# A change to a kernel

A Trainium2 kernel in raw Bass. Each change is traced through the code before it is run; then its result is given, and at the end why.

## The inputs

From the reference program:

~~~python
D_MODEL = 1024
BATCH = 1
SEQ = 256
DEPTH = 1
HEAD_DIM = 64
A_GROUPS = 4
A_WIDTH = A_GROUPS * HEAD_DIM
CHUNK = 128
B_HEADS = 6
B_WIDTH = B_HEADS * HEAD_DIM
DIL_PAIRS = ((128, 1), (512, 4), (2048, 16))
C_HEADS_PER_GROUP = 2
C_GROUPS = len(DIL_PAIRS)
C_HEADS = C_GROUPS * C_HEADS_PER_GROUP
C_WIDTH = C_HEADS * HEAD_DIM
C_DILATIONS = tuple(d for (w, d) in DIL_PAIRS for _ in range(C_HEADS_PER_GROUP))
N_OFFSETS = DIL_PAIRS[0][0] // DIL_PAIRS[0][1] + 1
MIX_WIDTH = A_WIDTH + B_WIDTH + C_WIDTH
IN_WIDTH = 2 * A_WIDTH + 3 * B_WIDTH + 3 * C_WIDTH
Q_BLOCK = 128
D_FF = 2816
CONV_WIDTH = 3
ROPE_THETA = 10000.0
EPS = 1e-6
N_MOD = 6
DEPTH_2 = 2
GRID_W = 64
N_HEADS = 16
N_KV_HEADS = 4
HEAD_DIM_2 = D_MODEL // N_HEADS
GROUP = N_HEADS // N_KV_HEADS
ATTN_QKV = N_HEADS * HEAD_DIM_2 + 2 * N_KV_HEADS * HEAD_DIM_2
GLA_HEADS = 4
GLA_DK = D_MODEL // 2 // GLA_HEADS
GLA_DV = D_MODEL // GLA_HEADS
GLA_QK = GLA_HEADS * GLA_DK
GLA_V = GLA_HEADS * GLA_DV
def setup_inputs(seed=0):
    out = dict(first_inputs(seed))
    for name, value in second_inputs(seed + 1).items():
        if name != "x":
            out[name + "_2"] = value
    return out
def setup_inputs(seed=0):
    import zlib
    import numpy as np
    out = dict(_drawn_inputs(seed))
    spreads = {}
    factors = {'g_sgu': 3.627,
     'conv_b': 2.971,
     'attn_q_norm_2': 8.0,
     'attn_k_norm_2': 6.744,
     'gla_b_gate_2': 3.091,
     'gla_out_norm_2': 3.114}
    for name, (base, spread) in spreads.items():
        noise = np.random.default_rng([zlib.crc32(name.encode()), seed]).standard_normal(out[name].shape)
        drawn = base * np.exp(spread * noise) if base else spread * noise
        out[name] = __import__('jax').numpy.asarray(drawn.astype(out[name].dtype))
    for name, factor in factors.items():
        out[name] = (out[name] * factor).astype(out[name].dtype)
    return out
~~~

## The kernel

This version passes the check below. Parts that the changes do not touch are left out, as marked.

~~~python
from contextlib import ExitStack
import numpy as np
import concourse.bass as bass
from concourse import mybir
ALU = mybir.AluOpType
ACT = mybir.ActivationFunctionType
AX = mybir.AxisListType
F32 = mybir.dt.float32
F32R = mybir.dt.float32r
P = 128
D = 1024
S = 256
KT = D // P
# ... lines 14 to 20 left out
CHUNK = KT * S
RAW_SLOTS = 4
SPLIT_SLOTS = 3
SP3 = 3 * P
ADA_BANK = 7
IN_BANKS = range(3)
MAGIC = 12582912.0
TWO_PI = (6.28125, 0.0019350051879882812, 3.0199159819e-07)
PI_BELOW = 3.1415925
# ... lines 30 to 35 stand in the diff
GLA = [12, 0, 1, 2, 3, 4, 5, 6, 7, 8, 9, 10, 11]
CONST_W = {
    "ident": P, "ones": P, "inv_freq": 1, "eps": 1, "one": 1, "ada_pick": 2, "ada_all": 1, "rope_swap": P, "tail": P, "tail_all": P, "before": P, "window": 3 * SP3, "upto": P,
    "axial_cos": S, "axial_sin": S, "head_mean": P,
    "head_pick": 2, "after": S, "twice": S, "scan_fwd": S, "scan_bwd": S,
# ... lines 41 to 48 left out
ROWS = [
    {"c": 8},
    {"b_ada": 48, "g_mix": 8, "g_ffn": 8, "g_final": 8, "g_sgu": 2},
# ... lines 52 to 87 left out
    out["after"], out["twice"] = np.tile(k > q, (1, TT)), np.tile(1.0 + (k == q), (1, TT))
# ... lines 89 to 97 left out
def weight_stream():
    ada = [("ada", p, q) for p in range(2, 6) for q in range(4)]
# ... lines 100 to 118 left out
STREAM = weight_stream()
LOAD_OF = {key: n for n, key in enumerate(STREAM)}
SPLITS = [key for key in STREAM if key[0] != "ada"]
SPLIT_OF = {key: n for n, key in enumerate(SPLITS)}
def schedule():
    ada = [("ada", p, q) for p in range(2, 6) for q in range(4)]
    s = [("setup",), ("ada", 1, 0), ("ada", 1, 1), ("turn_x",), ("rows", 1), ("ada", 1, 2), ("root", 0), ("ada", 1, 3),
         ("quarters", 0), ("mod", 1), ("gains", 0), ("total", 0), ("shift", 0), ("normed", 0), ("round", 0),
         ("shift", 1), ("round_low", 0), ("mod", 0, 0), ("first", 0), ("shift", 2), ("in_part", 0), ("shift", 3), ("in_part", 1),
         ("mod", 0, 1), ("first", 1), ("in_part", 2), ("in_part", 3)]
    extra = {0: [("angles",)], 1: [("rope", 0), ("rope", 1)], 2: [("rope", 2), ("rope", 3)], 3: [("rope", 4), ("rope", 5), ("w_sp",)],
# ... lines 130 to 135 left out
             10: [("stick_b", 4), ("stick_b", 5), ("win_c", 0), ("win_c", 1), ("split", 1, 0), ("split", 1, 1),
                  ("stick_c", 0), ("win_c", 2), ("win_c", 3), ("win_d", 0), ("stick_c", 1), ("split", 1, 2),
                  ("win_c", 4), ("win_c", 5), ("win_d", 1), ("split", 1, 3), ("stick_c", 2), ("mod", 3),
                  ("win_d", 2), ("split", 1, 4), ("split", 1, 5), ("split", 1, 6), ("split", 1, 7)]}
    extra[5].append(("mod", 2))
    for n in range(11):
# ... lines 142 to 148 stand in the diff
        s += [("ff_up", i)] if i < FF_STEPS else []
        s += [("mod", 5), ("gains", 3)] if i == 1 else []
        s += [("down", "down", i - 1)] if i > 0 else []
    s += [("add_down", "down"), ("unscaled", 3)] + [("squares", 2, n) for n in range(4)]
# ... lines 153 to 202 left out
def build(nc, a, out, known):
    marks, banks, counts, sems = {}, {}, {}, {}
    ctx = ExitStack()
    with ctx:
# ... lines 207 to 212 left out
        def mark(name, *event, by=1):
            counts[name] = counts.get(name, 0) + by
            assert (name, *event) not in marks, (name, event)
            marks[(name, *event)] = (name, counts[name])
            return sem(name), by
# ... lines 218 to 220 left out
        def at(*event):
            name, value = (event[0], 1) if known is None else known[0][event]
            return sem(name), value
        raw = sb("raw", [P, RAW_SLOTS, CHUNK])
# ... lines 225 to 229 left out
        mod = sb("mod", [P, 48])
        gain = sb("gain", [P, 4, KT])
        c_rep = sb("c_rep", [P, KT, 32])
        ada = sb("ada", [P, 2, D])
# ... lines 234 to 253 left out
        def cst(name):
            o, w = CONST_AT[name]
            return const[:, o:o + w]
        def col(name, i=0, n=1):
            return cols[:, COL_AT[name] + i:COL_AT[name] + i + n]
# ... lines 259 to 266 left out
        def take(pe, *job):
            if job[0] == "in":
                b = IN_BANKS[ring["chunks"] % len(IN_BANKS)]
                ring["chunks"] += 1
            else:
                b = ring["set"][ring["n"] % len(ring["set"])]
                ring["n"] += 1
            if b in ring["last"]:
                pe.wait_ge(*evacuated(*ring["last"][b]))
            ring["last"][b] = job
            banks[job] = b
            return psum[b]
        def bank(*job):
            return psum[0 if known is None else known[1][job]]
# ... lines 281 to 321 left out
        def wview(buf, slot, kt):
            return buf[:, slot, :].rearrange("p (k c) -> p k c", k=kt)
# ... lines 324 to 331 left out
        def landed(n):
            return at(f"raw_landed{n % RAW_SLOTS}", n)
        block = ctx.enter_context(nc.Block())
        @block.sync
        def _(sp):
# ... lines 337 to 394 left out
            def load_const(part):
                o, n = CONST_PARTS[part]
                sp.dma_start(const[:, o:o + n], a["const"][:, o:o + n]).then_inc(*mark(f"{part}_landed", 0, by=16))
            def load_rest():
                sp.dma_start(pos_i[:, :], a["positions"].broadcast_to([P, S])).then_inc(*mark("pos_landed", 0, by=16))
                load_const("rope_const")
            def load_mixers():
                load_const("more_const")
                sp.dma_start(w_sp_r, a["w_sp"][0].rearrange("g t s -> t g s")).then_inc(*mark("w_sp_landed", 0, by=16))
            def load_b_sp():
                for g in range(4):
                    sp.dma_start(b_sp_b[64 * (g % 2):64 * (g % 2) + 64, g // 2, :],
                                 a["b_sp"][0, g:g + 1, :].broadcast_to([64, P])).then_inc(*mark("b_sp_landed", g, by=16))
            between = {LOAD_OF[("ada", 1, 3)]: lambda: load_rows(1), LOAD_OF[("in", 1)] + 1: load_rest, LOAD_OF[("in", 2)] + 1: load_mixers,
                       LOAD_OF[("in", 3)]: lambda: load_rows(2), LOAD_OF[("in", 3)] + 1: lambda: load_rows(3),
                       LOAD_OF[("in", 4)]: lambda: load_rows(4), LOAD_OF[("in", 5)]: load_b_sp,
                       LOAD_OF[("gate", 4)]: lambda: load_const("late_const")}
            load_rows(0)
            load_const("const")
            for n, key in enumerate(STREAM):
                if n in between:
                    between[n]()
# ... lines 417 to 423 stand in the diff
                if key[0] == "wo":
                    t, c0 = key[1] // 2, 512 * (key[1] % 2)
                    w = a["attn_w_o_2"][0][:, c0:c0 + 512].rearrange("(t e j p) c -> t e p j c", t=2, e=2, j=4)
                    for e in range(2):
                        event = (n,) if e else (n, "part", e)
                        sp.dma_start(wview(raw, slot, 4)[HD * e:HD * e + HD, :, :], w[t, e])\
# ... lines 430 to 432 left out
                for j, (c0, src) in enumerate(parts):
                    dst = wview(raw, slot, kt)[:, :, c0:c0 + src.shape[2]]
                    event = (n,) if j == len(parts) - 1 else (n, "part", j)
                    sp.dma_start(dst, src).then_inc(*mark(f"raw_landed{slot}", *event, by=16))
            for t in range(TT):
                sp.wait_ge(*at("y_right", t))
                sp.dma_start(out[0, t * P:(t + 1) * P, 512:D], y_rows[:, t, 512:D])\
                    .then_inc(*mark("out_landed", t, by=16))
            sp.wait_ge(*at("out_landed", TT - 1))
            sp.wait_ge(*at("out_left_landed", TT - 1))
        @block.scalar
        def _(act):
            done = {"hi": 0}
            def weights_upto(n):
                while done["hi"] <= min(n, len(SPLITS) - 1):
                    m = done["hi"]
                    r = LOAD_OF[SPLITS[m]]
                    act.wait_ge(*landed(r))
                    if m >= SPLIT_SLOTS:
                        act.wait_ge(*at("chunk_used", m - SPLIT_SLOTS))
                    act.activation(chunk(w_hi, m % SPLIT_SLOTS, SPLITS[m]), chunk_raw(r % RAW_SLOTS, SPLITS[m]),
                                   ACT.Copy).then_inc(*mark("w_hi", m))
# ... lines 455 to 457 left out
            def high(idx, k, src, func=ACT.Copy, **kw):
# ... lines 459 to 469 left out
                act.activation(tiles(idx, k)[0], src, func, **kw).then_inc(*mark("high", idx, k))
# ... lines 471 to 481 left out
            def quarters(i):
                act.wait_ge(*at("job", "quarter", i))
                n = 2 if i == 2 else 1
                act.activation(work[:, 0:n, :].rearrange("p n s -> p (n s)"), bank("quarter", i)[:, 0:n * S], ACT.Copy)\
                    .then_inc(*mark("act_read", "quarter", i))
# ... lines 487 to 498 left out
            def total(i):
                act.wait_ge(*at("job", "sum", i))
                act.activation(rstd[:, :], bank("sum", i)[:, 0:S], ACT.Ln, scale=1.0 / (32 * D), bias=cst("eps"))\
                    .then_inc(*mark("act_read", "sum", i))
                act.wait_ge(*at("act_read", "sum", i))
                act.activation(rstd[:, :], rstd[:, :], ACT.Exp, scale=-0.5).then_inc(*mark("rstd", i))
            def copy(job, dst, func=ACT.Copy, **kw):
                act.wait_ge(*at("job", *job))
                act.activation(dst, bank(*job)[:, 0:S], func, **kw).then_inc(*mark("act_read", *job))
            def setup():
                act.dma_start(x_rows, a["x"][0].rearrange("(t p) c -> p t c", p=P)).then_inc(*mark("x_landed", 0, by=16))
                act.wait_ge(*at("cols", 0))
                act.activation(c_rep[:, :, :], col("c", 0, KT).rearrange("p (k o) -> p k o", o=1).broadcast_to([P, KT, 32]),
# ... lines 512 to 518 stand in the diff
                    act.activation(ada[:, p % 2, 0:512], bank("ada", p)[:, :], ACT.Copy).then_inc(*mark("act_read", "ada", p))
            def shift(c):
                if c % 2 == 1:
                    act.wait_ge(*at("ada_added", 0, c))
# ... lines 523 to 528 stand in the diff
                    act.activation(x_t[:, 2 * j:2 * j + 2, :], bank("x", j)[:, :].rearrange("p (k s) -> p k s", k=2),
                                   ACT.Copy).then_inc(*mark("act_read", "x", j))
                    for k in (2 * j, 2 * j + 1):
                        same(("x_new", 0, k), ("act_read", "x", j))
            def angles():
# ... lines 534 to 536 left out
            def root(i):
# ... lines 538 to 542 left out
            def round_first(n):
                weights_upto(n)
            def first(c):
                act.wait_ge(*at("dve_read", "mod", 0, c))
                for k in range(4 * c, 4 * c + 4):
                    act.wait_ge(*at("normed", 0, k))
                    high(0, k, y_t[:, k, :], ACT.Identity, bias=mod[:, k:k + 1])
            def scaled(i):
                for k in range(KT):
                    act.wait_ge(*at("normed", i, k))
# ... lines 553 to 584 left out
            def stick_a(h):
# ... lines 586 to 590 left out
                act.activation(stick(h), stick(h), ACT.Ln, bias=cst("one")).then_inc(*mark("stick_act", h, 2))
            def stick_b(h):
                act.wait_ge(*at("stick_tail", h))
                act.activation(stick(h), bank("stick", h)[:, 0:SP3], ACT.Exp).then_inc(*mark("act_read", "stick", h))
# ... lines 595 to 605 left out
            def win_c(h):
                act.wait_ge(*at("job", "win_t", h))
                act.activation(win_pt(h), bank("win_t", h)[:, 0:SP3], ACT.Copy).then_inc(*mark("act_read", "win_t", h))
            def project(kind, n):
                ahead((kind, n))
            def ff_up(i):
                if i == 1:
                    act.wait_ge(*at("ada_added", 5, 3))
# ... lines 614 to 650 left out
            def q_a(t):
# ... lines 652 to 660 left out
                act.activation(q_sq[:, t % 2, :], bank(*job)[:, 0:S], ACT.Square).then_inc(*mark("act_read", *job))
# ... lines 662 to 664 left out
            def k_b(t):
                act.wait_ge(*at("job", "k_mean", t))
                act.activation(k_rms[:, t, :], bank("k_mean", t)[:, 0:S], ACT.Ln, bias=cst("eps"))\
                    .then_inc(*mark("act_read", "k_mean", t))
                act.wait_ge(*at("act_read", "k_mean", t))
# ... lines 670 to 680 left out
            def att_exps(t):
# ... lines 682 to 684 left out
                for n in range(2):
                    for q in range(TT):
                        j = TT * n + q
                        act.activation(att_p[:, 2 * (t % 2) + n, q, :], bank("att", t, n)[:, q * S:(q + 1) * S], ACT.Exp,
                                       scale=q_mean[:, q, 2 * t + n:2 * t + n + 1], bias=pair_small(t, 1)[:, j:j + 1],
                                       accum_out=pair_small(t, 2)[:, j:j + 1])\
                            .then_inc(*(mark("act_read", "att", t, n) if q else mark("att_exp", t, n)))
            def att_b(t):
                for n in range(2):
# ... lines 694 to 696 left out
                    act.activation(att_pt[:, 2 * (t % 2) + n, :, :],
                                   bank("att_t", t, n)[:, :].rearrange("p (k s) -> p k s", k=TT), ACT.Copy)\
                        .then_inc(*mark("act_read", "att_t", t, n))
# ... lines 700 to 703 left out
            def mlp_up(layer, i, m=0):
# ... lines 705 to 723 left out
            def gla(n, m=0):
# ... lines 725 to 731 left out
            def silu(j):
                act.wait_ge(*at("dve_read", "gla", 9 + j // 2, j % 2))
                act.activation(gr[:, j, :], gr[:, j, :], ACT.Silu).then_inc(*mark("gla_gate", j))
            def gate(h):
# ... lines 736 to 738 left out
                for n in range(2):
                    act.activation(work[:, n, :], bank("logit", h)[:, n * S:(n + 1) * S], ACT.Abs,
                                   bias=col("b_gate", 4 * n + h)).then_inc(*mark("gate_abs", h, n))
# ... lines 742 to 744 left out
                act.activation(work[:, 0:2, :], work[:, 0:2, :], ACT.Ln, bias=cst("one")).then_inc(*mark("gate_ln", h))
# ... lines 746 to 751 left out
            def mix(h):
# ... lines 753 to 755 left out
                act.activation(pair[:, h % 2, :, :], bank("pair_fwd", h)[:, :].rearrange("p (t s) -> p t s", t=TT),
                               ACT.Copy).then_inc(*mark("act_read", "pair_fwd", h))
# ... lines 758 to 764 left out
            def head_root(h):
# ... lines 766 to 768 left out
                act.activation(work[:, h, :], bank("gla_sum", h)[:, 0:S], ACT.Ln, scale=1.0 / S, bias=cst("eps"))\
                    .then_inc(*mark("act_read", "gla_sum", h))
                act.wait_ge(*at("act_read", "gla_sum", h))
# ... lines 772 to 774 left out
            def finish():
                act.wait_ge(*at("w_lo", len(SPLITS) - 1))
                for t in range(TT):
# ... lines 778 to 789 left out
                        .then_inc(*mark("last_rstd", t))
                    act.wait_ge(*at("last_rstd", t))
                    act.wait_ge(*at("weighted", t, 0))
                    act.activation(y_rows[:, t, 0:512], weighted[:, t, 0:512], ACT.Identity, scale=small[:, 72 + t:73 + t])\
                        .then_inc(*mark("y_left", t))
# ... lines 795 to 801 stand in the diff
                     "project": project, "heads_out": heads_out, "ff_up": ff_up, "down": down, "qkv": qkv, "q_a": q_a,
                     "sums": sums, "k_a": k_a, "k_b": k_b, "values": values, "q_scale": q_scale, "att_exps": att_exps, "att_b": att_b,
                     "att_y": att_y, "mlp_up": mlp_up, "mlp_act": mlp_act, "gla": gla, "gla_in": gla_in, "gate": gate, "mix": mix,
                     "mixed": mixed, "down_rows": down_rows, "head_root": head_root, "finish": finish}
            for step in schedule():
                if step[0] in steps:
                    steps[step[0]](*step[1:])
        @block.vector
        def _(dve):
            done = {"lo": 0}
            def weights_lo_upto(n):
                while done["lo"] <= min(n, len(SPLITS) - 1):
                    m = done["lo"]
                    key = SPLITS[m]
                    r = LOAD_OF[key]
                    dve.wait_ge(*landed(r))
# ... lines 818 to 835 left out
            def gla(n, m=0):
                if m == 0:
                    ahead(("gla", n))
            def mlp_up(layer, i, m=0):
# ... lines 840 to 854 left out
            def sums():
# ... lines 856 to 859 left out
                dve.tensor_tensor(spare[:, 1, :], spare[:, 0, :], rstd[:, :], ALU.add).then_inc(*mark("log_both", 0))
# ... lines 861 to 883 left out
            def setup():
                columns(0)
            def angles():
# ... lines 887 to 896 left out
                dve.tensor_scalar(angle[:, 5, :], angle[:, 5, :], -MAGIC, None, ALU.add).then_inc(*mark("reduce", 3))
# ... lines 898 to 910 left out
            def mask_w_sp():
                dve.wait_ge(*at("more_const_landed", 0))
                for g in range(4):
                    dve.wait_ge(*at("job", "w_sp", 0))
                    dve.tensor_tensor(w_sp_t[:, g, :], bank("w_sp", 0)[:, g * P:(g + 1) * P], cst("upto"), ALU.mult)\
                        .then_inc(*(mark("dve_read", "w_sp", 0) if g == 3 else mark("w_sp_masked", g)))
            def modulation(p, q=None):
                if q is not None:
                    dve.wait_ge(*at("job", "mod", 0, q))
                    dve.tensor_tensor(mod[:, 4 * q:4 * q + 4], bank("mod", 0, q)[:, 0:4], col("b_ada", 4 * q, 4), ALU.add)\
                        .then_inc(*mark("dve_read", "mod", 0, q))
                    return
                dve.wait_ge(*at("job", "mod", p))
                sums = mod[:, KT * p:KT * p + KT].rearrange("p (h b) -> p b h", h=2)
                bias = col("b_ada", KT * p, KT).rearrange("p (h b) -> p b h", h=2)
                if p == 1:
                    dve.wait_ge(*at("cols", 1))
# ... lines 928 to 937 stand in the diff
                    dve.scalar_tensor_tensor(out=gain[:, 0, :], in0=mod[:, 8:16], scalar=1.0, in1=col("g_mix", 0, KT),
                                             op0=ALU.add, op1=ALU.mult).then_inc(*mark("gains", 0))
                elif n == 1:
                    dve.wait_ge(*at("dve_read", "mod", 2))
                    dve.tensor_scalar(gain[:, 2, :], mod[:, 16:24], 1.0, None, ALU.add).then_inc(*mark("gains", 1))
                elif n == 2:
                    dve.wait_ge(*at("dve_read", "mod", 4))
                    dve.scalar_tensor_tensor(out=gain[:, 1, :], in0=mod[:, 32:40], scalar=1.0,
                                             in1=col("g_ffn", 0, KT), op0=ALU.add, op1=ALU.mult)\
                        .then_inc(*mark("gains", 2))
                else:
                    dve.wait_ge(*at("dve_read", "mod", 5))
                    dve.tensor_scalar(gain[:, 3, :], mod[:, 40:48], 1.0, None, ALU.add).then_inc(*mark("gains", 3))
                    dve.wait_ge(*at("gains", 3))
            def normed(i, k):
                dve.scalar_tensor_tensor(out=y_t[:, k, :], in0=x_t[:, k, :], scalar=gain[:, i, k:k + 1],
                                         in1=rstd[:, :], op0=ALU.mult, op1=ALU.mult).then_inc(*mark("normed", i, k))
            def all_normed(i):
                dve.wait_ge(*at("rstd", i))
                dve.wait_ge(*at("gains", 2 * i))
                for k in range(KT):
                    normed(i, k)
            def round_low(n):
# ... lines 961 to 966 left out
            def first(c):
                for k in range(4 * c, 4 * c + 4):
                    low_of_scaled(0, k)
            def scaled(i):
                dve.wait_ge(*at("rstd", i))
                dve.wait_ge(*at("gains", 2 * i))
# ... lines 973 to 977 left out
            def rope(t):
                dve.wait_ge(*at("job", "rope", t))
# ... lines 980 to 986 left out
                dve.tensor_tensor(work[:, 1, :], bank("rope", t)[:, 0:S], angle[:, 0, :], ALU.mult)\
                    .then_inc(*mark("dve_read", "rope", t))
                dve.wait_ge(*at("dve_read", "rope", t))
                dst = cq_t[:, t, :] if t < 3 else ck_t[:, t - 3, :]
                dve.tensor_tensor(dst, work[:, 0, :], work[:, 1, :], ALU.add).then_inc(*mark("roped", t, 2))
            def v_norm():
                dve.wait_ge(*at("act_read", "in", IN_V, 1))
# ... lines 994 to 1003 left out
            def gate_mix():
                dve.wait_ge(*at("b_sp_landed", 3))
                for m in range(2):
                    dve.wait_ge(*at("job", "gated", m))
                    if m == 0:
                        dve.wait_ge(*at("low", 0, KT - 1))
                        dve.wait_ge(*at("act_read", "in", IN_U, 1))
                    dve.scalar_tensor_tensor(out=blocks3(work[:, 4 + m, :]), in0=blocks3(bank("gated", m)[:, 0:S]),
                                             scalar=col("g_sgu", m),
                                             in1=b_sp_b[:, m:m + 1, :].broadcast_to([P, TT, P]),
                                             op0=ALU.mult, op1=ALU.add).then_inc(*mark("dve_read", "gated", m))
# ... lines 1015 to 1021 left out
            def stick_a(h):
                dve.wait_ge(*at("stick_act", h, 2))
                dve.scalar_tensor_tensor(out=stick(h), in0=bank("stick", h)[:, 0:SP3], scalar=0.0, in1=stick(h),
                                         op0=ALU.max, op1=ALU.add).then_inc(*mark("stick_soft", h))
                dve.wait_ge(*at("stick_soft", h))
                dve.tensor_tensor(diag(stick(h)), diag(stick(h)), before(), ALU.mult).then_inc(*mark("stick_masked", h))
            def stick_b(h):
                dve.wait_ge(*at("act_read", "stick", h))
# ... lines 1030 to 1077 left out
            def project(kind, n):
                i = NEXT_NORM[kind]
                ahead((kind, n), 2 if n >= 2 else 1)
                for m in range(2):
                    k = 2 * n + m
                    dve.wait_ge(*at("job", kind, n, m))
                    if kind == "out":
                        if k == 0:
                            dve.wait_ge(*at("gains", 1))
# ... lines 1087 to 1124 left out
            def mlp_act(layer, i):
                if (layer, i) == (0, 1):
                    dve.memset(ada[:, 0, :], 0.0).then_inc(*mark("w_gate_zero", 0))
# ... lines 1128 to 1164 left out
            def turn(dst, src, *event):
# ... lines 1166 to 1171 left out
                dve.stream_shuffle(swapped, src, AXIAL_PAIRS).then_inc(*mark("turn_swapped", *event))
                dve.tensor_tensor(own, src, both("axial_cos"), ALU.mult).then_inc(*mark("turn_cos", *event))
# ... lines 1174 to 1177 left out
                dve.tensor_tensor(dst, own, swapped, ALU.add).then_inc(*mark(*event))
# ... lines 1179 to 1205 left out
            def att_a(t):
                if t >= 2:
                    dve.wait_ge(*at("act_read", "att", t - 2, 1))
# ... lines 1209 to 1219 left out
            def att_scale(t):
                dve.wait_ge(*at("act_read", "att", t, 1))
# ... lines 1222 to 1255 left out
            def gate(h):
# ... lines 1257 to 1270 left out
                dve.tensor_tensor_scan(work[:, 5, ::-1], cst("scan_bwd")[:, ::-1], work[:, 3, ::-1], 0.0,
                                       ALU.mult, ALU.add).then_inc(*mark("gate_sum", h, 1))
# ... lines 1273 to 1279 left out
            def keys(h):
                dve.wait_ge(*at("decay", h, 1))
                dve.wait_ge(*at("dve_read", "gla", 4, 1))
# ... lines 1283 to 1299 left out
            def mix(h):
                dst = pair[:, h % 2, :, :].rearrange("p t s -> p (t s)").rearrange("p (n c) -> p n c", c=P)[:, 0:4:3, :]
                dve.wait_ge(*at("act_read", "pair_fwd", h))
# ... lines 1303 to 1306 left out
                dve.tensor_tensor(dst, dst, blocks3(cst("twice")), ALU.mult).then_inc(*mark("paired", h))
# ... lines 1308 to 1322 left out
            def finish():
                dve.wait_ge(*at("g_last_landed", 0))
                for t in range(TT):
                    for half in range(2):
                        r = slice(512 * half, 512 * half + 512)
                        dve.wait_ge(*at("last_square", t, half))
                        if half == 0:
                            dve.tensor_scalar(small[:, 68 + t:69 + t], small[:, 64 + t:65 + t], 1.0 / D, EPS, ALU.mult, ALU.add)\
                                .then_inc(*mark("last_bias", t))
                        dve.tensor_tensor(weighted[:, t, r], sum_rows(t, half)[:, :], g_last[:, r], ALU.mult)\
                            .then_inc(*mark("weighted", t, half))
                    dve.wait_ge(*at("weighted", t, 1))
                    dve.wait_ge(*at("last_rstd", t))
# ... lines 1336 to 1342 stand in the diff
                     "project": project, "ff_up": ff_up, "mlp_act": mlp_act, "add_down": add_down, "q_b": q_b, "q_turn": q_turn,
                     "k_a": k_a, "k_b": k_b, "k_c": k_c, "att_a": att_a, "att_scale": att_scale,
                     "att_y": att_y, "gla_in": gla_in, "gate": gate, "keys": keys, "mix": mix,
                     "mixed": mixed, "head_norm": head_norm, "head_gate": head_gate, "down_rows": down_rows, "finish": finish}
            for step in schedule():
                if step[0] in steps:
                    steps[step[0]](*step[1:])
        @block.tensor
        def _(pe):
            seen = set()
            first_sums = []
            def operand(idx, k):
                if (idx, k) not in seen:
                    seen.add((idx, k))
# ... lines 1357 to 1420 left out
            def setup():
                pe.wait_ge(*at("const_landed", 0))
                turn_rows(0)
            def turn_x():
                pe.wait_ge(*at("x_landed", 0))
                for j in range(4):
                    dst = take(pe, "x", j)
                    for kk in range(2):
                        for t in range(TT):
                            k = 2 * j + kk
                            ins = pe.transpose(dst[:, kk * S + t * P:kk * S + t * P + P],
                                               x_rows[:, t, k * P:k * P + P], cst("ident"))
                    ins.then_inc(*mark("job", "x", j))
            def turn_w_sp():
                pe.wait_ge(*at("w_sp_landed", 0))
                dst = take(pe, "w_sp", 0)
                for g in range(4):
# ... lines 1438 to 1443 stand in the diff
                    if ADA_BANK in ring["last"]:
                        pe.wait_ge(*evacuated(*ring["last"][ADA_BANK]))
                    ring["last"][ADA_BANK] = ("ada", p)
                    banks[("ada", p)] = ADA_BANK
                    pe.wait_ge(*at("c_act", 0))
                pe.wait_ge(*landed(r))
                src = wview(raw, r % RAW_SLOTS, 2)
                for kk in range(2):
                    for half in range(2):
                        g = 32 * (2 * kk + half)
                        ins = pe.matmul(dst[g:g + 32, :], c_rep[:, 2 * q + kk, :], src[:, kk, 512 * half:512 * half + 512],
                                        start=(q == 0), stop=(q == 3), skip_group_check=True)
                ins.then_inc(*mark("ada_added", p, q))
            def shift(c):
                r, half = LOAD_OF[("ada", 0, c)], c // 2
                dst = psum[ADA_BANK]
                if c % 2 == 0:
                    pe.wait_ge(*(at("act_read", "ada", 1) if c == 0 else at("act_read", "ada", 0, 0)))
                    ring["last"][ADA_BANK] = ("ada", 0, half)
                    banks[("ada", 0, half)] = ADA_BANK
                pe.wait_ge(*landed(r))
                src = wview(raw, r % RAW_SLOTS, 4)
                for k in range(4):
                    ins = pe.matmul(dst[32 * k:32 * k + 32, :], c_rep[:, 4 * (c % 2) + k, :], src[:, k, :], start=(c % 2 == 0),
                                    stop=(c % 2 == 1), skip_group_check=True)
                ins.then_inc(*mark("ada_added", 0, c))
            def modulation(p, q=None):
                if q is not None:
                    pe.wait_ge(*at("act_read", "ada", 0, q))
                    dst = take(pe, "mod", 0, q)
                    for b in range(4):
                        ins = pe.matmul(dst[:, b:b + 1], ada[:, 0, 512 * q + b * P:512 * q + (b + 1) * P], cst("ada_all"),
# ... lines 1476 to 1490 stand in the diff
                def low_part(m, tiles):
                    for k in tiles:
                        ins = crossed(first_sums[m], wview(w_lo, slot, KT)[:, k, m * P:m * P + P], h_hi[:, k, :], k == KT - 1)
                    return ins
                if c == 0:
                    first_sums.extend(take(pe, *key, m)[:, 0:S] for m in range(2))
# ... lines 1497 to 1500 left out
                for k in (2 * c, 2 * c + 1):
                    operand(0, k)
                    for m in range(2):
                        high_by_both(first_sums[m], wview(w_hi, slot, KT)[:, k, m * P:m * P + P],
# ... lines 1505 to 1513 left out
            def rope(t):
                if t == 0:
                    pe.wait_ge(*at("rope_const_landed", 0))
                pe.wait_ge(*at("act_read", "in", t // 2, t % 2))
                pe.matmul(take(pe, "rope", t)[:, 0:S], cst("rope_swap"), cqk[:, t, :], start=True, stop=True)\
                    .then_inc(*mark("job", "rope", t))
# ... lines 1520 to 1530 left out
            def stick_a(h):
                if h % 2:
                    return
                pe.wait_ge(*at("act_read", "in", 5, 1))
# ... lines 1535 to 1560 left out
            def stick_c(m):
                dst = take(pe, "stick_o", m)
                pe.wait_ge(*at("stick_weight", 2 * m + 1))
                pe.wait_ge(*at("act_read", "in", 10, 1))
# ... lines 1565 to 1585 left out
            def win_d(m):
                dst = take(pe, "win_o", m)
                pe.wait_ge(*at("act_read", "win_t", 2 * m + 1))
                values_out(dst, m, 6 * HD, (win_pt(2 * m), win_pt(2 * m + 1))).then_inc(*mark("job", "win_o", m))
            def project(kind, n):
# ... lines 1591 to 1617 left out
            def mlp_up(layer, i, m=None):
# ... lines 1619 to 1714 left out
            def heads_out(q, half):
# ... lines 1716 to 1719 left out
                def high_part(o):
                    b = 4 + o // 2
                    first = q < 2 and half == 0 and o % 2 == 0
# ... lines 1723 to 1779 left out
            def sums():
                pe.wait_ge(*at("act_read", "quarter", 2))
                dst = take(pe, "sum", 2)
                for n in range(2):
                    ins = pe.matmul(dst[:, n * S:(n + 1) * S], cst("ones"), work[:, n, :], start=True, stop=True,
                                    skip_group_check=True)
                ins.then_inc(*mark("job", "sum", 2))
            def total(i):
                if i not in (4, 6):
                    factor(i)
            def factor(i):
                pe.wait_ge(*at("act_read", "quarter", i))
# ... lines 1792 to 1794 left out
            def r_cols(i):
                pe.wait_ge(*(at("rstd_both", 3) if i == 3 else at("rstd", i)))
                dst, src = take(pe, "r_cols", i), (rstd_x if i == 3 else rstd)
# ... lines 1798 to 1801 left out
            def q_b(c):
                dst = take(pe, "q_mean", c)
                for e in range(2):
                    t = 2 * c + e
                    pe.wait_ge(*at("act_read", "qkv", 2 + t // 2, t % 2))
# ... lines 1807 to 1833 left out
            def att_o(t):
                pe.wait_ge(*at("act_read", "att_t", t, 1))
                pe.wait_ge(*at("act_read", "qkv", V_CHUNK, 1))
                dst = take(pe, "att_o", t)
                for n in range(2):
                    g = 2 * (t // 4) + n
                    for k in range(TT):
                        ins = pe.matmul(dst[HD * n:HD * n + HD, 0:S], v2[:, k, g * HD:g * HD + HD],
                                        att_pt[:, 2 * (t % 2) + n, k, :], start=(k == 0), stop=(k == TT - 1),
                                        skip_group_check=True)
                ins.then_inc(*mark("job", "att_o", t))
            def gla(n, m=None):
# ... lines 1846 to 1848 left out
                    feature_tile(6, ("gla", n), m)
# ... lines 1850 to 1852 left out
                    project_chunk(6, ("gla", n), token_tile if 5 <= n < 9 else feature_tile)
            def logits(pair_of):
                if pair_of == 0:
                    pe.wait_ge(*at("w_gate_landed", 3, 1))
                    pe.wait_ge(*at("dve_read", "gla", 0, 0))
# ... lines 1858 to 1866 left out
            def mix(h):
# ... lines 1868 to 1874 left out
                for t in range(TT):
                    ins = pe.matmul(bwd[:, t * P:t * P + P], ke[:, h, 1, t * P:t * P + P],
                                    qe[:, h, 1, t * P:t * P + P], start=True, stop=True, skip_group_check=True)
                ins.then_inc(*mark("job", "pair_bwd", h))
            def mixed(h):
                pe.wait_ge(*at("paired", h))
                pe.wait_ge(*at("act_read", "gla", 8, 1))
                for m in range(2):
                    dst = take(pe, "gla_o", h, m)
# ... lines 1884 to 1886 left out
                    ins.then_inc(*mark("job", "gla_o", h, m))
            def head_sum(h):
                dst = take(pe, "gla_sum", h)[:, 0:S]
                for m in range(2):
                    pe.wait_ge(*at("gla_square", h, m))
# ... lines 1892 to 1898 stand in the diff
                     "mlp_up": mlp_up, "down": down, "reserve": reserve, "heads_out": heads_out, "add_down": add_down,
                     "qkv": qkv, "q_b": q_b, "k_b": k_b,
                     "sums": sums, "quarters": quarters, "total": total, "r_cols": r_cols, "att_a": att_a, "att_b": att_b, "att_o": att_o,
                     "gla": gla, "logits": logits, "mix": mix, "mixed": mixed, "head_sum": head_sum,
                     "down_rows": down_rows, "x_rows": x_into_sums}
            for step in schedule():
                if step[0] in steps:
                    steps[step[0]](*step[1:])
    return marks, banks
_INS = ['x', 'c', 'positions', 'w_ada', 'b_ada', 'g_mix', 'w_in', 'g_sgu', 'w_sp', 'b_sp', 'w_out', 'g_ffn', 'w_up',
# ... lines 1909 to 1925 left out
~~~

## The check

Each version is built for the chip and then run in the instruction-level simulator with its race detector on. The run must end, and the outputs must be finite and agree with the reference within bounds. A version can fail by a data race, a semaphore race, a deadlock, NaN or inf, wrong values, a read of memory that it has not written, or a refusal by the build. The simulator fills memory that was never written with NaN and refuses most reads of bytes that still belong to an earlier tile. The race detector takes semaphore waits and drains, with what follows from them, as order. Queue order serves between TensorE's matmuls and transposes, except in the row-tile case below; on another engine it does not order a compute instruction's write after an earlier compute instruction's read, whatever the distance. It also counts as data races, when nothing orders them, two engines on one PSUM bank and 32-partition quadrant, reads included; two matmuls from different row tiles of one tiling mode into one bank and quadrant; and two Pool instructions in which different Q7 cores both read or both write the same 16 partitions, the cores being counted from each operand's start partition. A wait on an engine's compute instruction covers its earlier compute instructions. Most reads of SBUF or PSUM bytes last written under another tensor's name are refused, padding included.

## Change 1, to the kernel above

~~~diff
--- before.py
+++ after.py
@@ -30,6 +30,7 @@
 IN_COLS = [1664, 1920, 2176, 512, 768, 1024, 0, 256, 1280, (1536, 2432), 2560]
 IN_U, IN_V = 6, 7
 ADA_BESIDE = [0, 1, 1, 2, 1, 1, 1, 1, 2, 1, 1]
+ON_DVE = (4,)
 K_CHUNK, V_CHUNK = 0, 1
 EARLY = 2
 AXIAL_PAIRS = [(lane + 16) % 32 for lane in range(32)]
@@ -142,7 +143,7 @@
         s.append(("in", n))
         s += [ada.pop(0) for _ in range(ADA_BESIDE[n])]
         s += extra.get(n, [])
-    s += [("gains", 1), ("project", "out", 0), ("project", "out", 1), ("project", "out", 2), ("mod", 4),
+    s += [("gains", 1), ("project", "out", 0), ("fold", 4), ("project", "out", 1), ("project", "out", 2), ("mod", 4),
           ("project", "out", 3), ("gains", 2), ("ada", 5, 0), ("root", 1), ("quarters", 1), ("ada", 5, 1), ("total", 1), ("ada", 5, 2),
           ("scaled", 1), ("ada", 5, 3)]
     for i in range(FF_STEPS + 1):
@@ -417,7 +418,7 @@
                 if n >= RAW_SLOTS:
                     old = STREAM[n - RAW_SLOTS]
                     if old[0] == "ada":
-                        sp.wait_ge(*at("ada_added", *old[1:]))
+                        sp.wait_ge(*at("ada_scaled" if old[1] in ON_DVE else "ada_added", *old[1:]))
                     else:
                         sp.wait_ge(*at("w_lo", SPLIT_OF[old]))
                 slot = n % RAW_SLOTS
@@ -512,7 +513,7 @@
                                ACT.Silu).then_inc(*mark("c_act", 0))
                 act.preload_act_table_set("natural_log_exp_and_others")
             def ada_sums(p, q):
-                if q == 3:
+                if q == 3 and p not in ON_DVE:
                     act.wait_ge(*at("ada_added", p, 3))
                     if p > 1:
                         act.wait_ge(*(at("job", "mod", 0, 1) if p == 2 else at("job", "mod", p - 2)))
@@ -523,6 +524,9 @@
                     o = 512 * (c // 2)
                     act.activation(ada[:, 0, o:o + 512], bank("ada", 0, c // 2)[:, :], ACT.Copy)\
                         .then_inc(*mark("act_read", "ada", 0, c // 2))
+            def fold(p):
+                act.wait_ge(*at("job", "fold", p))
+                act.activation(ada[:, p % 2, 0:S], bank("fold", p)[:, 0:S], ACT.Copy).then_inc(*mark("act_read", "fold", p))
             def turn_x():
                 for j in range(4):
                     act.wait_ge(*at("job", "x", j))
@@ -795,7 +799,7 @@
                     act.wait_ge(*at("y_left", t))
                     act.dma_start(out[0, t * P:(t + 1) * P, 0:512], y_rows[:, t, 0:512])\
                         .then_inc(*mark("out_left_landed", t, by=16))
-            steps = {"setup": setup, "ada": ada_sums, "turn_x": turn_x, "angles": angles, "root": root, "round": round_first, "shift": shift, "first": first, "scaled": scaled,
+            steps = {"setup": setup, "ada": ada_sums, "fold": fold, "turn_x": turn_x, "angles": angles, "root": root, "round": round_first, "shift": shift, "first": first, "scaled": scaled,
                      "split": split, "silu": silu, "unscaled": unscaled,
                      "squares": squares, "quarters": quarters, "total": total, "in": take_in, "v_norm": v_norm,
                      "stick_a": stick_a, "stick_b": stick_b, "win_a": win_a, "win_b": win_b, "win_c": win_c,
@@ -928,10 +932,33 @@
                     dve.tensor_tensor(sums, bank("mod", p)[:, 0:KT].rearrange("p (b h) -> p b h", h=2), bias, ALU.add)\
                         .then_inc(*mark("dve_read", "mod", p))
                     return
+                if p in ON_DVE:
+                    folded = bank("mod", p)[:, 0:S:32].rearrange("p (b g) -> p g b", g=4)
+                    dve.tensor_tensor(mod[:, KT * p:KT * p + KT].rearrange("p (g b) -> p g b", b=2), folded,
+                                      col("b_ada", KT * p, KT).rearrange("p (g b) -> p g b", b=2), ALU.add)\
+                        .then_inc(*mark("dve_read", "mod", p))
+                    return
                 groups = bank("mod", p)[:, 0:512:32].rearrange("p (b k h) -> p b h k", k=2, h=2)
                 dve.tensor_reduce(sums, groups, AX.X, ALU.add).then_inc(*mark("mod_summed", p))
                 dve.wait_ge(*at("mod_summed", p))
                 dve.tensor_tensor(sums, sums, bias, ALU.add).then_inc(*mark("dve_read", "mod", p))
+            def ada_step(p, q):
+                if p not in ON_DVE:
+                    return
+                r, total = LOAD_OF[("ada", p, q)], ada[:, p % 2, :]
+                dve.wait_ge(*landed(r))
+                if q == 0:
+                    dve.wait_ge(*at("c_act", 0))
+                    dve.wait_ge(*at("job", "mod", p - 2))
+                for kk in range(2):
+                    k, src = 2 * q + kk, wview(raw, r % RAW_SLOTS, 2)[:, kk, :]
+                    if k == 0:
+                        ins = dve.tensor_scalar(total, src, c_rep[:, 0, 0:1], None, ALU.mult)
+                    else:
+                        dve.wait_ge(*(at("ada_scaled", p, q - 1) if kk == 0 else at("ada_half", p, q)))
+                        ins = dve.scalar_tensor_tensor(out=total, in0=src, scalar=c_rep[:, k, 0:1], in1=total,
+                                                       op0=ALU.mult, op1=ALU.add)
+                    ins.then_inc(*(mark("ada_scaled", p, q) if kk else mark("ada_half", p, q)))
             def gains(n):
                 if n == 0:
                     dve.wait_ge(*at("dve_read", "mod", 1))
@@ -1336,7 +1363,7 @@
                     dve.tensor_scalar(y_rows[:, t, 512:D], weighted[:, t, 512:D], small[:, 72 + t:73 + t], None, ALU.mult)\
                         .then_inc(*mark("y_right", t))
             steps = {"setup": setup, "rows": columns, "angles": angles, "w_sp": mask_w_sp, "in": take_in, "down": down, "qkv": qkv,
-                     "gla": gla, "mlp_up": mlp_up, "mod": modulation, "gains": gains, "normed": all_normed, "round_low": round_low, "first": first, "scaled": scaled, "rope": rope,
+                     "gla": gla, "mlp_up": mlp_up, "mod": modulation, "ada": ada_step, "gains": gains, "normed": all_normed, "round_low": round_low, "first": first, "scaled": scaled, "rope": rope,
                      "v_norm": v_norm, "gate_mix": gate_mix, "stick_a": stick_a, "stick_b": stick_b,
                      "stick_c": stick_c, "win_a": win_a, "win_b": win_b, "win_d": win_d, "split": split,
                      "unscaled": unscaled, "sums": sums, "r_cols": r_cols, "rescale": rescale, "heads_out": heads_out,
@@ -1438,6 +1465,8 @@
                     ins = pe.transpose(dst[:, g * P:(g + 1) * P], w_sp_r[:, g, :], cst("ident"))
                 ins.then_inc(*mark("job", "w_sp", 0))
             def ada_step(p, q):
+                if p in ON_DVE:
+                    return
                 r = LOAD_OF[("ada", p, q)]
                 dst = psum[ADA_BANK]
                 if q == 0:
@@ -1476,15 +1505,22 @@
                                         start=True, stop=True)
                     ins.then_inc(*mark("job", "mod", 0, q))
                     return
-                pe.wait_ge(*at("act_read", "ada", p))
+                pe.wait_ge(*(at("act_read", "fold", p) if p in ON_DVE else at("act_read", "ada", p)))
                 dst = take(pe, "mod", p)
-                for b in range(4):
+                for b in range(2 if p in ON_DVE else 4):
                     sums = ada[:, p % 2, b * P:(b + 1) * P]
                     if p == 1:
                         ins = pe.matmul(dst[:, 2 * b:2 * b + 2], sums, cst("ada_pick"), start=True, stop=True)
                     else:
                         ins = pe.transpose(dst[:, b * P:(b + 1) * P], sums, cst("ident"))
                 ins.then_inc(*mark("job", "mod", p))
+            def fold(p):
+                pe.wait_ge(*at("ada_scaled", p, 3))
+                dst = take(pe, "fold", p)
+                for g in range(4):
+                    ins = pe.matmul(dst[32 * g:32 * g + 32, 0:S], cst("ones")[:, 0:32], ada[:, p % 2, g * S:g * S + S],
+                                    start=True, stop=True, skip_group_check=True)
+                ins.then_inc(*mark("job", "fold", p))
             def in_part(c):
                 key = ("in", 0)
                 slot = weights(key)
@@ -1892,7 +1928,7 @@
                     ins = pe.matmul(dst, cst("ones"), gla_sq[:, 2 * (h % 2) + m, :], start=(m == 0), stop=(m == 1))
                 ins.then_inc(*mark("job", "gla_sum", h))
             steps = {"setup": setup, "rows": turn_rows, "turn_x": turn_x, "w_sp": turn_w_sp, "ada": ada_step, "shift": shift, "in_part": in_part,
-                     "mod": modulation,
+                     "mod": modulation, "fold": fold,
                      "in": take_in, "rope": rope,
                      "gate_mix": gate_mix, "stick_a": stick_a, "stick_b": stick_b, "stick_c": stick_c,
                      "win_a": win_a, "win_c": win_c, "win_d": win_d, "project": project, "ff_up": ff_up,
~~~

### Trace

1. The hunks in order.
- `ON_DVE = (4,)` selects modulation part 4.
- The schedule gains `("fold", 4)` between `project out 0` and `project out 1`.
- SP releases a part-4 `raw` slot on `ada_scaled` instead of `ada_added`.
- ACT skips its part-4 copy out of bank 7. It gains `fold`, PSUM to `ada[:, 0, 0:256]`.
- DVE gains `ada_step`, which accumulates into `ada[:, 0, :]`, with semaphores `ada_half` and `ada_scaled`. Its `modulation` gets a strided read for part 4.
- PE returns early from `ada_step` for part 4. Its `modulation` does two transposes. It gains `fold`, four matmuls into one ring bank.
- The three step tables register the new names.

2. When do the part-4 steps run? The `ada` list holds parts 2 to 5, four entries each. `ADA_BESIDE` sums to 12. Popping gives (2,0) at n=1, (2,1) at 2, (2,2) and (2,3) at 3, (3,0) to (3,3) at 4 to 7, (4,0) and (4,1) at 8, (4,2) at 9, (4,3) at 10. `("mod", 2)` ends `extra[5]`, so it precedes (4,0). Part 5 is placed explicitly later.

3. Is the accumulation ordered on DVE?
- At q=0, kk=0, k=0: `tensor_scalar` writes `total` and marks `ada_half 4 0`.
- At kk=1, k=1: it waits on `ada_half 4 0` and marks `ada_scaled 4 0`.
- At q=1, kk=0, k=2: it waits on `ada_scaled 4 0`.
- At q=3, kk=1, k=7: it waits on `ada_half 4 3` and marks `ada_scaled 4 3`.

Every read-after-write has a semaphore, which matters because the Trainium skill's Vector page says the drain does not make a same-engine read-after-write safe. `out` and `in1` are the same range element for element. Each semaphore is raised by this engine only.

4. Are the first write's predecessors done? `ada[:, 0, :]` last served part 2: ACT copied into it, and PE read it in `mod 2` after `act_read ada 2`. DVE waits `at("job", "mod", p - 2)`, which is `mod 2`, so both the ACT write and the PE reads precede. `c_rep` comes behind `c_act 0`. `raw` is covered by `landed(r)` each q.

5. Is the `raw` slot reused too soon? SP waits `ada_scaled 4 q`, marked on the second product; that wait covers the first, whose read is earlier on DVE. PE no longer reads this slot. Only one load per slot is in flight, so `raw_landed` increments stay separate.

6. Operands: `src` is `[128, 1024]` in SBUF, `c_rep[:, k, 0:1]` a `[P, 1]` scalar, `total` `[128, 1024]`. All start at partition 0, so no quadrant mismatch arises. The `sb` calls for `raw`, `c_rep` and `ada` name no dtype; the default itself is left out, and the old fp32-style matmuls and ACT copies used the same three tensors together.

7. Arithmetic of the fold. Per lane, `ada[p, j]` holds the sum over k of c[k,p] times W[k*128+p, j]. The matmul with `cst("ones")[:, 0:32]` sums over 128 lanes and leaves 32 equal rows: partitions 32g to 32g+31 hold column g*256+j for j in 0..255. Is `ones` really 1.0? `gla_sum` uses the same constant with `scale=1.0 / S` over two tiles of 128 lanes, consistent with 1.0. ACT copies all 128 partitions by 256 columns, so no unwritten byte is read.

8. Two transposes put block b at columns b*128 to b*128+127. Column b*128+32g at partition p is W-column g*256+b*128+p. `0:S:32` gives eight columns, indexed 4b+g, regrouped to (g, b). The destination `mod[:, 32:40]` as `(g b)` has index 2g+b, matching column (2g+b)*128. The bias has the same layout. For g=3, b=1 the index is 7 and the column 896: right.

9. Bank legality. The four fold matmuls use all 128 rows and four column positions, one quadrant each. The PSUM page of the Trainium skill makes groups in different quadrants of one bank independent, so `start=True` four times clears nothing needed. Each output is 256 fp32, within a bank. The mark on the last matmul covers the earlier ones.

10. Reuse of the ring bank: `take` waits for `evacuated` of the old job. ACT marks `act_read fold 4`, DVE marks `dve_read mod 4`. The body of `evacuated` is left out, so how it picks the reader for a new name cannot be read.

11. Ordering around `ada[:, 0, 0:256]`: PE fold waits `ada_scaled 4 3`. ACT's write waits `job fold`, after all PE reads. PE `mod 4` waits `act_read fold 4`. The later `memset` of `ada[:, 0, :]` is on DVE, after DVE waited `job mod 4`; covered.

12. Waits removed: PE's and ACT's part-4 ones. Part 5 at q=0 looks up `ring["last"][ADA_BANK]`, now ("ada", 3), marked `act_read ada 3`. ACT's part-5 copy waits `job mod 3`, the last reader of `ada[:, 1, :]`. No printed line still names `ada_added 4` or `act_read ada 4`.

13. Can it deadlock? DVE now releases `raw` slots in its own program order, and `ahead` makes DVE itself wait for later loads. The stream order and the `in` lookahead are left out. If the stream follows the schedule, it reads in 8, (4,0), (4,1), in 9, (4,2), in 10, (4,3), out 0. At `in 8` a lookahead of one needs in 9, whose slot belonged to the load just before in 8, a part-3 load released by PE. At `in 9`, in 10 needs the slot of (4,0), already consumed by DVE. At `in 10`, out 0 needs the slot of in 9, released by `w_lo`. A lookahead of two at `in 8` would need (4,0) before DVE reaches it, and would hang; the printed `project` uses two only for `n >= 2`, and nothing printed shows two for `in`. This stays the open risk.

14. Fold waits: PE reaches it after `project out 0`. ACT waits `job fold` after its own `project out 0` step, and needs nothing later. DVE's `ada_scaled 4 3` is before its `extra[10]` work. No cycle appears among these lines.

15. Weighing: values, layout and orders all close. The riskiest new access is the first DVE write to `ada[:, 0, :]`, closed by `dve.wait_ge(*at("job", "mod", p - 2))`. The remaining doubt is a hang through unseen lookahead. The forecast is a pass.

Verdict before the run: it passes the check (chance of passing: 77 in 100).

### Result

The version passed the check. It also gave the right result on a Trainium2 chip.

## Why change 1 passed

A near version deadlocked:

~~~text
DeadlockException: Deadlock detected!
simulate(): machine quiescent with 11 timeline(s) still parked — deadlock:
  Core 0: PE waits for ACT, ACT waits for PE.
  Core 0: PE is stuck at I-4278 (EventSemaphore, just before kernel.py:1513): act_read (Sem125) is 4 and must be >= 5. ACT I-457 (Activation, kernel.py:520) would add 1, but ACT is stuck at it; 111 more instructions would add to it.
  Core 0: ACT is stuck at I-457 (Activation, kernel.py:520): ada_added (Sem107) is 4 and must be >= 8. PE I-4291 (Matmult, kernel.py:1496) would add 1, but comes 11 instructions after I-4278, where PE is stuck; 19 more instructions would add to it.
[cut]
~~~

From that version to this one:

~~~diff
--- before.py
+++ after.py
@@ -419,5 +419,5 @@
                     old = STREAM[n - RAW_SLOTS]
                     if old[0] == "ada":
-                        sp.wait_ge(*at("ada_added", *old[1:]))
+                        sp.wait_ge(*at("ada_scaled" if old[1] in ON_DVE else "ada_added", *old[1:]))
                     else:
                         sp.wait_ge(*at("w_lo", SPLIT_OF[old]))
@@ -956,8 +956,8 @@
                         ins = dve.tensor_scalar(total, src, c_rep[:, 0, 0:1], None, ALU.mult)
                     else:
-                        dve.wait_ge(*(at("ada_added", p, q - 1) if kk == 0 else at("ada_half", p, q)))
+                        dve.wait_ge(*(at("ada_scaled", p, q - 1) if kk == 0 else at("ada_half", p, q)))
                         ins = dve.scalar_tensor_tensor(out=total, in0=src, scalar=c_rep[:, k, 0:1], in1=total,
                                                        op0=ALU.mult, op1=ALU.add)
-                    ins.then_inc(*(mark("ada_added", p, q) if kk else mark("ada_half", p, q)))
+                    ins.then_inc(*(mark("ada_scaled", p, q) if kk else mark("ada_half", p, q)))
             def gains(n):
                 if n == 0:
@@ -1516,5 +1516,5 @@
                 ins.then_inc(*mark("job", "mod", p))
             def fold(p):
-                pe.wait_ge(*at("ada_added", p, 3))
+                pe.wait_ge(*at("ada_scaled", p, 3))
                 dst = take(pe, "fold", p)
                 for g in range(4):
~~~

The change could most easily break in how a wait value is made. `mark` sets `counts[name] = counts.get(name, 0) + by` as the code is traced, and the vector block is traced before the tensor block. In the near version DVE marked its four part-4 steps on `ada_added`, so they took values 1 to 4, and PE's part 1 took 5 to 8. In the run, part 1 comes first and part 4 only from `("in", 8)`.

The message fits. ACT waits for `ada_added` to be at least 8 at the part-1 copy, but it is 4: PE's four part-1 steps are done. PE waits in `mod 1` for `act_read` to reach 5, which that copy would raise. PE's next increment, I-4291, stands behind I-4278. The additions recount to 4 + 1 + 19 = 24, six parts of four, with DVE's four among them.

Here `mark("ada_scaled", p, q) if kk else mark("ada_half", p, q)` gives DVE names that no other engine raises, so trace order and run order agree. SP and the PE `fold` wait on the same new name. The rule comes from the code: a name's values follow tracing order, so where a wait takes a count short of the total, engines that share a name must raise it in that order, held to it by waits or drains. In the kernel before the change, PE alone raised `ada_added` in the printed lines.

The trace in hindsight. The forecast was right. Step 3 holds the deciding fact, "Each semaphore is raised by this engine only", but never says that `mark` numbers events in tracing order, so it does not explain why a shared name would hang. Step 15 names a different riskiest point, the first write to `ada[:, 0, :]`. Step 4 is false for half of the columns: ACT's part-2 copy writes only `ada[:, 0, 0:512]`, so columns 512 to 1023 last served part 0, written in `shift` and read by PE in `mod 0 1`. Its conclusion stands, because PE runs `mod 0 1` before `mod 2` and ACT's part-2 copy waits `at("job", "mod", 0, 1)`. Recounted: `ADA_BESIDE` sums to 12, `0:S:32` gives 8 columns, and g=3, b=1 gives index 7 and column 896. Step 6 rested on a left-out dtype, step 10 on the left-out `evacuated`, and step 13 on the left-out stream order and lookahead. The pass settles for these inputs that none of the three breaks the check, and the chip run gave the right result.

To carry over. When work moves to another engine and wait values are counted while tracing, check that each semaphore name is still raised by one engine, or that waits or drains hold the increments to the order in which they were counted, or that every wait on the name takes the total.
